# A change to a kernel

A Trainium2 kernel in Tile for eight cores. Each change is traced through the code before it is run; then its result is given, and at the end why.

## The inputs

From the reference program:

~~~python
D_MODEL = 2048
BATCH = 1
SEQ = 128
DEPTH = 2
DEC_BATCH = 1
DEC_SEQ = 512
PAST_LEN = 128
GRID_W = 64
N_HEADS = 16
N_KV_HEADS = 4
HEAD_DIM = 128
GROUP = N_HEADS // N_KV_HEADS
BRANCH = N_HEADS * HEAD_DIM
KV_W = N_KV_HEADS * HEAD_DIM
PROJ_W = 2 * BRANCH + 2 * KV_W
N_MIXERS = 2
N_WINDOW_LAYERS = (DEPTH + 1) // 2
WINDOW = 128
Q_BLOCK = 128
ROPE_THETA = 10000.0
EPS = 1e-6
NEG_INF = -1e30
kernel_name = "hybrid_dit_prefix_window_axial_gqa_step"
_drawn_inputs = setup_float32
def setup_float32(seed: int = 0) -> dict:
    key = jax.random.key(0)
    ks = jax.random.split(key, 14)
    f32 = jnp.float32
    cache_shape = (DEC_BATCH, DEPTH, PAST_LEN, N_KV_HEADS, HEAD_DIM)
    return {
        "x_prompt": jax.random.normal(ks[0], (BATCH, SEQ, D_MODEL), f32),
        "x_sample": jax.random.normal(ks[1], (DEC_BATCH, DEC_SEQ, D_MODEL), f32),
        "c": jax.random.normal(ks[2], (DEC_BATCH, D_MODEL), f32),
        "cache_k": jax.random.normal(ks[3], cache_shape, f32),
        "cache_v": jax.random.normal(ks[4], cache_shape, f32),
        "c_ctx": jax.random.normal(ks[5], (D_MODEL,), f32),
        "norm_g": 1.0 + 0.02 * jax.random.normal(ks[6], (DEPTH, D_MODEL), f32),
        "w_mod": 0.5 * D_MODEL ** -0.5 * jax.random.normal(ks[7], (DEPTH, D_MODEL, 3 * D_MODEL), f32),
        "b_mod": 0.02 * jax.random.normal(ks[8], (DEPTH, 3 * D_MODEL), f32),
        "w_in": D_MODEL ** -0.5 * jax.random.normal(ks[9], (DEPTH, D_MODEL, PROJ_W), f32),
        "q_norm_g": 1.0 + 0.02 * jax.random.normal(ks[10], (DEPTH, HEAD_DIM), f32),
        "k_norm_g": 1.0 + 0.02 * jax.random.normal(ks[11], (DEPTH, HEAD_DIM), f32),
        "sinks": jax.random.normal(ks[12], (N_WINDOW_LAYERS, N_HEADS), f32),
        "w_out": BRANCH ** -0.5 * jax.random.normal(ks[13], (DEPTH, BRANCH, D_MODEL), f32),
    }
def setup_float32(seed=0):
    import zlib
    import numpy as np
    out = dict(_drawn_inputs(seed))
    spreads = {}
    factors = {'cache_k': 5.351,
     'cache_v': 4.281,
     'norm_g': 2.9,
     'q_norm_g': 8.0,
     'k_norm_g': 2.82,
     'sinks': 8.0}
    for name, (base, spread) in spreads.items():
        noise = np.random.default_rng([zlib.crc32(name.encode()), seed]).standard_normal(out[name].shape)
        drawn = base * np.exp(spread * noise) if base else spread * noise
        out[name] = __import__('jax').numpy.asarray(drawn.astype(out[name].dtype))
    for name, factor in factors.items():
        out[name] = (out[name] * factor).astype(out[name].dtype)
    return out
def setup_inputs():
    return {k: jnp.asarray(v).astype(jnp.bfloat16) for k, v in setup_float32(0).items()}
~~~

## The kernel

This version passes the check below. Lines that stand in the diff are not repeated here, as marked.

~~~python
import math
import numpy as np
import ml_dtypes
from concourse import mybir
import concourse.bass as bass
AF = mybir.ActivationFunctionType
ALU = mybir.AluOpType
AX = mybir.AxisListType
BF = mybir.dt.bfloat16
F32 = mybir.dt.float32
HF = mybir.dt.float16
P = 128
NC8 = 8
KT = 16
NCH = 5
EPS = 1e-6
NEG = -1e30
def input_shard_spec():
    r8 = ("core_a", "core_b", "hbm")
    r4 = ("core_a", "core_b")
    return {
        "x_prompt": (None, None, r8),
        "x_sample": (None, None, r8),
        "norm_g": (None, r8),
        "sinks": (None, r8),
        "cache_k": (None, None, None, r4, None),
        "cache_v": (None, None, None, r4, None),
        "w_out": (None, None, r8),
    }
def _consts():
# ... lines 31 to 40 stand in the diff
    nxt = np.where(i[None, :] <= i[:, None], 0.0, NEG)
    m = np.concatenate([ident, prev, nxt], axis=1)
    return np.ascontiguousarray(t.astype(np.float32)), np.ascontiguousarray(m.astype(ml_dtypes.bfloat16))
def kernel(tc, ins, outs):
    nc = tc.nc
    pid = nc.sync.partition_id()
    cs_np, m_np = _consts()
    cs_d = nc.inline_tensor(cs_np, name="rope_tab")
    m_d = nc.inline_tensor(m_np, name="mask_tab")
    def after(ins_, *deps):
        for d in deps:
            tc.add_manual_dep(
                ins_.ins, d.ins.name,
                mybir.DependencyInfo(mybir.DependencyClass.Sync, mybir.DependencyReason.DATA),
                reason="load pacing",
            )
    with (
        tc.sbuf_pool(name="const", bufs=1) as cp,
        tc.sbuf_pool(name="wt", bufs=1) as wp,
        tc.sbuf_pool(name="xch", bufs=1) as xp,
        tc.sbuf_pool(name="act", bufs=1) as ap_,
        tc.sbuf_pool(name="wk", bufs=2) as wk,
        tc.psum_pool(name="ps", bufs=1) as pp,
    ):
        h_all = [xp.tile([P, NC8, 2 * P], HF, name=f"hT_{c}") for c in range(NCH)]
        y_all = [xp.tile([P, NC8, 2 * P], HF, name=f"yT_{c}") for c in range(NCH)]
        hT = [h_all, h_all]
        yT = [y_all, y_all]
        ssq0_all = xp.tile([NC8, NCH * P], F32, name="ssq0_all")
        ssq1_all = [xp.tile([NC8, P], F32, name=f"ssq1_all{c}") for c in range(NCH)]
        kv_all = [xp.tile([P, NC8, 2 * P], BF, name=f"kv_all{l}") for l in range(2)]
        shared = [t[:] for t in h_all + y_all + ssq1_all + kv_all] + [ssq0_all[:]]
# ... lines 73 to 79 stand in the diff
                s = cc.sems[sem_i[0]]
                sem_i[0] += 1
                inc = cc.remote_dma_broadcast_einops(dst, src, remote_sem=s, repeat=pattern)
                cc.wait_inc(s, inc, acquire=[dst])
            xtok = ap_.tile([P, NCH, 256], BF, name="xtok")
            nc.sync.dma_start(out=xtok[:, 0, :], in_=ins["x_prompt"][0])
# ... lines 86 to 96 stand in the diff
                    in_=ins["b_mod"][l].rearrange("(w r) -> w r", w=3)[:, bass.ds(pid * 256, 256)].rearrange(
# ... lines 98 to 163 stand in the diff
            nc.vector.memset(eps2[:, 1:2], 128.0 * EPS)
            nc.vector.memset(eps2[:, 2:3], 1.0)
            idh = cp.tile([P, P], HF, name="idh")
            nc.vector.tensor_copy(idh[:], ident)
            ones_b = cp.tile([P, P], BF, name="ones_b")
            nc.vector.memset(ones_b[:], 1.0)
            ones_f = cp.tile([NC8, P], F32, name="ones_f")
            nc.vector.memset(ones_f[:], 1.0)
            def ps(tag="pj", dt=HF):
                if tag == "pj":
                    return pp.tile([P, 512], F32, name="pj", bufs=2)
                if tag == "S":
                    return pp.tile([P, 1024], F32, name="S", bufs=2)
                if tag == "pt":
                    return pp.tile([P, 1024], dt, name="pt", bufs=1)
                if tag == "o":
                    return pp.tile([P, 512], F32, name="o", bufs=1)
            pt = ps("pt", BF)
            nc.tensor.transpose(pt[:, 0:48], rows[:], ident[0:48, 0:48])
            vec = cp.tile([P, 48], F32, name="vec")
            nc.vector.tensor_copy(vec[:], pt[:, 0:48])
            th_c = cp.tile([P, 32], F32, name="th_c")
            nc.vector.tensor_scalar(th_c[:], vec[:, 0:32], -80.0, None, op0=ALU.max)
            nc.scalar.activation(th_c[:], th_c[:], AF.Exp, scale=-1.0)
            nc.scalar.activation(th_c[:], th_c[:], AF.Ln, bias=eps2[:, 2:3])
            nc.scalar.activation(th_c[:], th_c[:], AF.Exp, scale=-1.0)
            sc = cp.tile([P, KT, 2], HF, name="sc")
            nc.vector.tensor_tensor(
                sc[:].rearrange("p k s -> p s k"), th_c[:].rearrange("p (s k) -> p s k", s=2),
                vec[:, 0:32].rearrange("p (s k) -> p s k", s=2), op=ALU.mult
            )
            x0T = ap_.tile([P, 2, NCH * P], BF, name="x0T")
            for g in range(0, 10, 5):
                pt = ps("pt", BF)
                for j in range(5):
                    nc.tensor.transpose(pt[:, j * P : (j + 1) * P], xtok[:, j, (g // 5) * P : (g // 5 + 1) * P], ident)
                nc.vector.tensor_copy(x0T[:, g // 5, :], pt[:, 0 : 5 * P])
            sq0 = ap_.tile([P, 2, NCH * P], BF, name="sq0")
            for h in range(2):
                nc.scalar.activation(sq0[:, h, :], x0T[:, h, :], AF.Square)
            row0 = cp.tile([1, NCH * P], F32, name="row0")
            for a, b in ((0, 512), (512, 640)):
                pr = ps()
                for h in range(2):
                    nc.tensor.matmul(pr[0:1, 0 : b - a], ones_b[:, 0:1], sq0[:, h, a:b], start=h == 0, stop=h == 1)
# ... lines 209 to 219 stand in the diff
                        )
                n = 2 * len(whichs)
                m = cp.tile([P, n, 2], F32, name=f"mod{l}_{whichs[0]}")
                b0 = 36 + 6 * l + 2 * whichs[0]
                nc.vector.tensor_tensor(
                    m[:], pm[:, 0 : 2 * n].rearrange("p (i s) -> p i s", s=2),
# ... lines 226 to 233 stand in the diff
                    nc.vector.tensor_scalar(a[:, h, :], m[:, 2 + h, :], 1.0, gv, op0=ALU.add, op1=ALU.mult)
                nc.vector.tensor_scalar(a[:], a[:], math.sqrt(2048.0), None, op0=ALU.mult)
                modv[l] = (a, m)
            def mod_gate(l):
                m = mod_gemv(l, (2,))
                return m
            def rs_from(pss, n, name):
                rs = wk.tile([P, n], F32, name=name, bufs=2 if n == P else 1)
                nc.scalar.activation(rs[:], pss, AF.Ln, bias=eps2[:, 0:1])
                nc.scalar.activation(rs[:], rs[:], AF.Exp, scale=-0.5)
                return rs
            def h_own(l, c, xT, rs):
                a, m = modv[l]
                s = 1 if c == 0 else 0
                ho = wk.tile([P, 2, P], HF, name="ho", bufs=3)
# ... lines 249 to 287 stand in the diff
                st["qT"] = [ap_.tile([P, 2, P], HF, name=f"qT{c}") for c in range(NCH)]
                st["sz"] = [ap_.tile([P, 2, P], BF, name=f"sz{c}") for c in range(NCH)]
                st["r3"] = [ap_.tile([P, 4], F32, name=f"r3_{c}") for c in range(NCH)]
                st["nr"] = [ap_.tile([P, 2], F32, name=f"nr_{c}") for c in range(NCH)]
                kT, v = st["kT"], st["v"]
                pt = ps("pt", BF)
                nc.tensor.transpose(pt[:, 0:P], kctx[:, l, :], ident)
                nc.vector.tensor_copy(kT[:, 5, :], pt[:, 0:P])
                last = {}
                def qkv(c):
                    pj = ps()
                    st["pj", c] = pj
                    for k in range(KT):
                        last["qkv", c] = nc.tensor.matmul(
                            pj[:], hT[l][c][:, k // 2, (k % 2) * P : (k % 2 + 1) * P], wq[l][:, k, :],
                            start=k == 0, stop=k == KT - 1,
                        )
                    r3 = st["r3"][c]
                    ss = wk.tile([P, 4], F32, name="ss", bufs=2)
                    junk = wk.tile([P, P], BF, name="junk", bufs=2)
                    for i in range(3):
                        nc.scalar.activation(junk[:], pj[:, i * P : (i + 1) * P], AF.Square, accum_out=ss[:, i : i + 1])
# ... lines 310 to 315 stand in the diff
                        nc.vector.tensor_tensor(
                            qk[:, 0:2, :], pj[:, 0:256].rearrange("p (h d) -> p h d", h=2), g3[:, 0:2, :], op=ALU.mult
                        )
                        nc.vector.scalar_tensor_tensor(
# ... lines 320 to 327 stand in the diff
                        m1 = wk.tile([P, 3, P], F32, name="m1", bufs=2)
                        m2 = wk.tile([P, 3, P], F32, name="m2", bufs=2)
                        nc.vector.tensor_tensor(
                            m1[:], pj[:, 0:384].rearrange("p (h d) -> p h d", h=3), ta[:, b], op=ALU.mult
                        )
                        pv = pj[:, 0:384].rearrange("p (h x f) -> p h x f", h=6, x=2)
                        tv = tb[:, b].rearrange("p h (a x f) -> p (h a) x f", a=2, x=2)
                        mv = m2[:].rearrange("p h (a x f) -> p (h a) x f", a=2, x=2)
                        for x in range(2):
                            nc.vector.tensor_tensor(mv[:, :, x, :], pv[:, :, 1 - x, :], tv[:, :, x, :], op=ALU.mult)
                        nc.vector.tensor_tensor(m1[:, 2, :], m1[:, 2, :], m2[:, 2, :], op=ALU.add)
                        nc.scalar.activation(qk[:, 2, :], m1[:, 2, :], AF.Copy, scale=r3[:, 2:3])
                        nc.vector.tensor_tensor(qk[:, 0:2, :], m1[:, 0:2, :], m2[:, 0:2, :], op=ALU.add)
                    nc.vector.tensor_scalar(st["nr"][c][:], r3[:, 0:2], -1.0, None, op0=ALU.mult)
                def kvout():
                    bcast(kv_all[l][:], st["kvo"][:].rearrange("p a b -> p (a b)"), "R p f -> S p R f")
                    for i in range(2):
                        nc.sync.dma_start(
                            out=outs[2 + i][0, l],
                            in_=kv_all[l][:].rearrange("p (j two) f -> p j two f", two=2)[:, :, 0, i * P : (i + 1) * P],
                        )
                def tr(c):
                    qk = st["qk", c]
                    pt = ps("pt")
                    for i in range(3):
                        nc.tensor.transpose(pt[:, i * P : (i + 1) * P], qk[:, i, :], idh[:])
                    nc.vector.tensor_copy(st["qT"][c][:].rearrange("p h t -> p (h t)"), pt[:, 0:256])
                    nc.vector.tensor_copy(kT[:, c, :], pt[:, 256:384])
                def zproj(c):
                    pj = ps()
                    for h in range(2):
                        for k in range(KT):
                            last["z", c] = nc.tensor.matmul(
                                pj[:, h * P : (h + 1) * P], wz[l][:, k, h * P : (h + 1) * P],
                                hT[l][c][:, k // 2, (k % 2) * P : (k % 2 + 1) * P],
                                start=k == 0, stop=k == KT - 1,
                            )
                    th = wk.tile([P, 2, 256], F32, name="th", bufs=1)
                    nc.vector.tensor_scalar(th[:, 0, :], pj[:, 0:256], -80.0, None, op0=ALU.max)
# ... lines 367 to 375 stand in the diff
                    if l == 0:
                        lo, hi = max(1, c - 1), min(4, c + 1)
                        masks = {}
                        if c - 1 >= 1:
                            masks[c - 1] = mprev
                        if c + 1 <= 4:
                            masks[c + 1] = mnext
                        return list(range(lo, hi + 1)) + [5], masks
                    return [1, 2, 3, 4, 5], {}
                def smax(c, h):
                    slots, masks = keys(c)
                    n = len(slots) * P
                    S = ps("S")
                    q = st["qT"][c][:, h, :]
                    j = 0
                    while j < len(slots):
                        s0 = slots[j]
                        if s0 in masks:
                            nc.tensor.matmul(S[:, j * P : (j + 1) * P], q, kT[:, s0, :], start=True, stop=False)
                            nc.tensor.matmul(S[:, j * P : (j + 1) * P], ident, masks[s0], start=False, stop=True)
                            j += 1
                            continue
                        e = j
                        while e < len(slots) and slots[e] == s0 + (e - j) and slots[e] not in masks and (e // 4) == (j // 4):
                            e += 1
                        nc.tensor.matmul(
                            S[:, j * P : e * P], q, kT[:, s0 : s0 + e - j, :].rearrange("p a b -> p (a b)"),
                            start=True, stop=True,
                        )
                        j = e
                    rm = wk.tile([P, 4], F32, name="rm", bufs=6)
                    nc.vector.reduce_max(rm[:, 0:1], S[:, 0:n], axis=AX.X)
                    if l == 0:
                        nc.vector.tensor_scalar(
                            rm[:, 1:2], rm[:, 0:1], st["nr"][c][:, h : h + 1], nsink[:, h : h + 1], op0=ALU.mult, op1=ALU.min
                        )
                    else:
                        nc.vector.tensor_scalar(rm[:, 1:2], rm[:, 0:1], st["nr"][c][:, h : h + 1], None, op0=ALU.mult)
                    Pm = wk.tile([P, 5 * P], HF, name="Pm", bufs=4)
                    nc.scalar.activation(
                        Pm[:, 0:n], S[:, 0:n], AF.Exp, bias=rm[:, 1:2], scale=st["r3"][c][:, h : h + 1], accum_out=rm[:, 2:3]
# ... lines 417 to 426 stand in the diff
                    if h == 0:
                        st["PT", c] = wk.tile([P, 5, 2, P], HF, name="PT", bufs=2)
                    PT, Pm = st["PT", c], st["Pm", c, h]
                    pt = ps("pt")
                    for j in range(len(slots)):
                        nc.tensor.transpose(pt[:, j * P : (j + 1) * P], Pm[:, j * P : (j + 1) * P], idh[:])
                    src = pt[:, 0:n].rearrange("p (j q) -> p j q", q=P)
                    if h == 0:
                        nc.vector.tensor_copy(PT[:, 0 : len(slots), h, :], src)
                    else:
                        nc.scalar.activation(PT[:, 0 : len(slots), h, :], src, AF.Copy)
                def pv(c):
                    slots, _ = keys(c)
                    PT = st["PT", c]
                    o = ps("o")
                    for j, s0 in enumerate(slots):
                        vv = vctx[:, l, :] if s0 == 5 else v[:, s0, :]
                        nc.tensor.matmul(
                            o[:, 0:256], vv, PT[:, j].rearrange("p h q -> p (h q)"), start=j == 0, stop=j == len(slots) - 1
                        )
# ... lines 447 to 472 stand in the diff
            def O0(c):
                s = 1 if c == 0 else 0
                pj = ps()
                for o in range(2):
                    for k in range(KT):
                        o0["last", c] = nc.tensor.matmul(
                            pj[:, o * P : (o + 1) * P], wo[0][:, k, o * P : (o + 1) * P],
                            yT[0][c][:, k // 2, (k % 2) * P : (k % 2 + 1) * P], start=k == 0, stop=k == KT - 1,
                        )
# ... lines 482 to 492 stand in the diff
                sq = o0["sq", c]
                for o in range(2):
                    nc.tensor.matmul(pr[0:1, 0:P], ones_b[:, 0:1], sq[:, o, :], start=o == 0, stop=o == 1)
                row = wk.tile([1, P], F32, name="row1", bufs=2)
                nc.vector.tensor_copy(row[:], pr[0:1, 0:P])
                bcast(ssq1_all[c][:], row[:], "R p f -> S (R p) f")
            def B0(c):
                pr2 = ps("o")
# ... lines 501 to 550 stand in the diff
                for k in range(KT):
                    nc.tensor.matmul(
                        pj[:, 0:256], yT[1][c][:, k // 2, (k % 2) * P : (k % 2 + 1) * P], wo[1][:, k, :],
                        start=k == 0, stop=k == KT - 1,
                    )
# ... lines 556 to 570 stand in the diff
~~~

## The check

Each version is built for the chip and then run in the instruction-level simulator with its race detector on. The run must end, and the outputs must be finite and agree with the reference within bounds. A version can fail by a data race, a semaphore race, a deadlock, NaN or inf, wrong values, a read of memory that it has not written, or a refusal by the build. The simulator fills memory that was never written with NaN and refuses most reads of bytes that still belong to an earlier tile. Tile gives a tile its slot at its first write; tiles of one tag take their slots in the order in which the code first writes them, while other ready work may be reordered; a deadlock over slots is found when the kernel is built.

## Change 1, to the kernel above

~~~diff
--- before.py
+++ after.py
@@ -31,10 +31,13 @@
     row = np.repeat(np.arange(8), 64).astype(np.float32)
     col = np.tile(np.arange(64), 8).astype(np.float32)
     inv = (np.float32(10000.0) ** (-np.arange(32, dtype=np.float32) / np.float32(32))).astype(np.float32)
-    ang = np.stack([row[:, None] * inv, col[:, None] * inv], axis=1)
-    cos, sin = np.cos(ang), np.sin(ang)
-    t = np.stack([cos, sin, -sin], axis=0)
-    t = t.reshape(3, 4, P, 64).transpose(2, 0, 1, 3).reshape(P, 3 * 4 * 64)
+    rang, cang = row[:, None] * inv, col[:, None] * inv
+    t = np.zeros((P, 3, 5, 32), np.float32)
+    for b in range(4):
+        t[:, 0, b], t[:, 1, b] = np.cos(rang[b * P : (b + 1) * P]), np.sin(rang[b * P : (b + 1) * P])
+    t[:, 0, 4], t[:, 1, 4] = np.cos(cang[:P]), np.sin(cang[:P])
+    t[:, 2] = -t[:, 1]
+    t = t.reshape(P, 480)
     i = np.arange(P)
     ident = np.eye(P, dtype=np.float32)
     prev = np.where(i[None, :] >= i[:, None], 0.0, NEG)
@@ -73,7 +76,12 @@
         nsem = 1 + 2 * NCH + 2 * NCH + NCH + 2 + NCH
         with (
             tc.collective(replica_groups=[list(range(8))], shared_outs=shared, sems=nsem) as cc,
-            tc.manual_schedule(engines={mybir.EngineType.PE}),
+            tc.manual_schedule(
+                engines={
+                    mybir.EngineType.PE, mybir.EngineType.DVE, mybir.EngineType.Activation,
+                    mybir.EngineType.Pool, mybir.EngineType.SP,
+                }
+            ),
         ):
             sem_i = [0]
             def bcast(dst, src, pattern):
@@ -86,11 +94,48 @@
             nc.sync.dma_start(out=xtok[:, 1:5, :], in_=ins["x_sample"][0].rearrange("(b p) c -> p b c", p=P))
             msk = cp.tile([P, 3 * P], BF, name="msk")
             ident, mprev, mnext = msk[:, 0:P], msk[:, P : 2 * P], msk[:, 2 * P : 3 * P]
-            nc.sync.dma_start(out=msk[:], in_=m_d[:, :])
+            nc.scalar.dma_start(out=msk[:], in_=m_d[:, :])
             rows = cp.tile([48, P], BF, name="rows")
-            nc.sync.dma_start(out=rows[0:16, :], in_=ins["c"][0].rearrange("(k p) -> k p", p=P))
-            nc.sync.dma_start(out=rows[16:32, :], in_=ins["c_ctx"].rearrange("(k p) -> k p", p=P))
-            nc.sync.dma_start(out=rows[32:36, :], in_=ins["norm_g"].rearrange("l (h p) -> (l h) p", p=P))
+            nc.scalar.dma_start(out=rows[0:16, :], in_=ins["c"][0].rearrange("(k p) -> k p", p=P))
+            nc.scalar.dma_start(out=rows[16:32, :], in_=ins["c_ctx"].rearrange("(k p) -> k p", p=P))
+            nc.scalar.dma_start(out=rows[32:36, :], in_=ins["norm_g"].rearrange("l (h p) -> (l h) p", p=P))
+            wm = {}
+            wq = [wp.tile([P, KT, 512], BF, name=f"wq{l}") for l in range(2)]
+            wz, wo = {}, {}
+            hist = []
+            def paced(out, in_, depth=3):
+                d = nc.sync.dma_start(out=out, in_=in_)
+                if len(hist) >= depth:
+                    after(d, hist[-depth])
+                hist.append(d)
+            def load_mod(l, whichs, depth=3):
+                src = ins["w_mod"][l].rearrange("(k p) c -> p k c", p=P)
+                if 2 in whichs:
+                    wm[l, 2] = wp.tile([P, KT, 256], BF, name="wm_g")
+                else:
+                    wm[l, 0] = wp.tile([P, KT, 512], BF, name="wm_s")
+                for w in whichs:
+                    for k in range(0, KT, 4):
+                        dst = wm[l, 2][:, k : k + 4, :] if w == 2 else wm[l, 0][:, k : k + 4, w * 256 : (w + 1) * 256]
+                        paced(dst, src[:, k : k + 4, bass.ds(pid * 256 + w * 2048, 256)], depth)
+            def load_wq(l):
+                src = ins["w_in"][l].rearrange("(k p) c -> p k c", p=P)
+                for k in range(0, KT, 4):
+                    r = slice(k, k + 4)
+                    paced(wq[l][:, r, 0:256], src[:, r, bass.ds(pid * 256, 256)])
+                    paced(wq[l][:, r, 256:384], src[:, r, bass.ds((pid // 2) * 128 + 4096, 128)])
+                    paced(wq[l][:, r, 384:512], src[:, r, bass.ds((pid // 2) * 128 + 4608, 128)])
+            def load_wz(l):
+                src = ins["w_in"][l].rearrange("(k p) c -> p k c", p=P)
+                wz[l] = wp.tile([P, KT, 256], BF, name="wz")
+                for k in range(0, KT, 4):
+                    paced(wz[l][:, k : k + 4, :], src[:, k : k + 4, bass.ds(pid * 256 + 2048, 256)])
+            def load_wo(l):
+                src = ins["w_out"][l].rearrange("(k p) c -> p k c", p=P)
+                wo[l] = wp.tile([P, KT, 256], BF, name="wo")
+                for k in range(0, KT, 4):
+                    paced(wo[l][:, k : k + 4, :], src[:, k : k + 4, :])
+            load_mod(0, (0, 1), depth=6)
             for l in range(2):
                 nc.sync.dma_start(
                     out=rows[36 + 6 * l : 42 + 6 * l, :],
@@ -98,66 +143,22 @@
                         "w (h p) -> w h p", p=P
                     ),
                 )
-            wm = {}
-            wq = [wp.tile([P, KT, 512], BF, name=f"wq{l}") for l in range(2)]
-            wz, wo = {}, {}
-            def load_mod(l, whichs, deps=(), step=8, depth=0):
-                hist = []
-                src = ins["w_mod"][l].rearrange("(k p) c -> p k c", p=P)
-                if 2 in whichs:
-                    wm[l, 2] = wp.tile([P, KT, 256], BF, name="wm_g")
-                else:
-                    wm[l, 0] = wp.tile([P, KT, 512], BF, name="wm_s")
-                for w in whichs:
-                    for k in range(0, KT, step):
-                        if w == 2:
-                            dst = wm[l, 2][:, k : k + step, :]
-                        else:
-                            dst = wm[l, 0][:, k : k + step, w * 256 : (w + 1) * 256]
-                        d = nc.sync.dma_start(out=dst, in_=src[:, k : k + step, bass.ds(pid * 256 + w * 2048, 256)])
-                        after(d, *deps)
-                        if depth and len(hist) >= depth:
-                            after(d, hist[-depth])
-                        hist.append(d)
-            def load_win(l, k, n, deps=(), what="qkvz"):
-                src = ins["w_in"][l].rearrange("(k p) c -> p k c", p=P)
-                r = slice(k, k + n)
-                ds = []
-                if "z" in what and l not in wz:
-                    wz[l] = wp.tile([P, KT, 256], BF, name="wz")
-                if "q" in what:
-                    ds.append(nc.sync.dma_start(out=wq[l][:, r, 0:256], in_=src[:, r, bass.ds(pid * 256, 256)]))
-                if "k" in what:
-                    ds.append(nc.sync.dma_start(out=wq[l][:, r, 256:384], in_=src[:, r, bass.ds((pid // 2) * 128 + 4096, 128)]))
-                    ds.append(nc.sync.dma_start(out=wq[l][:, r, 384:512], in_=src[:, r, bass.ds((pid // 2) * 128 + 4608, 128)]))
-                if "z" in what:
-                    ds.append(nc.sync.dma_start(out=wz[l][:, r, :], in_=src[:, r, bass.ds(pid * 256 + 2048, 256)]))
-                for d in ds:
-                    after(d, *deps)
-            def load_wo(l, deps=()):
-                src = ins["w_out"][l].rearrange("(k p) c -> p k c", p=P)
-                wo[l] = wp.tile([P, KT, 256], BF, name="wo")
-                for k in range(0, KT, 8):
-                    d = nc.sync.dma_start(out=wo[l][:, k : k + 8, :], in_=src[:, k : k + 8, :])
-                    after(d, *deps)
-            load_mod(0, (0, 1), step=4, depth=3)
-            for k in range(0, KT, 8):
-                load_win(0, k, 8, what="z")
-            cst = cp.tile([P, 3, 4, 64], F32, name="cst")
+            load_wz(0)
+            cst = cp.tile([P, 3, 5, 32], F32, name="cst")
             gb = [cp.tile([P, 2, P], BF, name=f"gb{l}") for l in range(2)]
             snk = cp.tile([P, 2], BF, name="snk")
             kctx = cp.tile([P, 2, P], BF, name="kctx")
             vctx = cp.tile([P, 2, P], BF, name="vctx")
-            for k in range(0, KT, 4):
-                load_win(0, k, 4, what="qk")
-            nc.sync.dma_start(out=cst[:], in_=cs_d[:, :].rearrange("p (a b c) -> p a b c", a=3, b=4))
-            for l in range(2):
+            def load_small(l):
                 nc.sync.dma_start(out=gb[l][:, 0, :], in_=ins["q_norm_g"][l : l + 1, :].broadcast_to([P, P]))
                 nc.sync.dma_start(out=gb[l][:, 1, :], in_=ins["k_norm_g"][l : l + 1, :].broadcast_to([P, P]))
-            nc.sync.dma_start(out=snk[:], in_=ins["sinks"][0:1, :].broadcast_to([P, 2]))
-            for l in range(2):
                 nc.sync.dma_start(out=kctx[:, l, :], in_=ins["cache_k"][0, l, :, 0, :])
                 nc.sync.dma_start(out=vctx[:, l, :], in_=ins["cache_v"][0, l, :, 0, :])
+            nc.sync.dma_start(out=cst[:], in_=cs_d[:, :].rearrange("p (a b c) -> p a b c", a=3, b=5))
+            nc.sync.dma_start(out=snk[:], in_=ins["sinks"][0:1, :].broadcast_to([P, 2]))
+            load_small(0)
+            load_wq(0)
+            load_small(1)
             nc.scalar.preload_act_table_set("natural_log_exp_and_others")
             eps2 = cp.tile([P, 3], F32, name="eps2")
             nc.vector.memset(eps2[:, 0:1], 2048.0 * EPS)
@@ -209,11 +210,13 @@
                 nc.vector.tensor_copy(row0[:, a:b], pr[0:1, 0 : b - a])
             bcast(ssq0_all[:], row0[:], "R p f -> S (R p) f")
             modv = {}
-            def mod_gemv(l, whichs):
+            def mod_gemv(l, whichs, mid=None):
                 pm = ps("o")
                 for i, (w, h) in enumerate([(w, h) for w in whichs for h in range(2)]):
                     src = wm[l, 2] if w == 2 else wm[l, 0]
                     off = (0 if w == 2 else w * 256) + h * P
+                    if i == 2 and mid is not None:
+                        mid()
                     for k in range(KT):
                         nc.tensor.matmul(
                             pm[:, 2 * i : 2 * i + 2], src[:, k, off : off + P], sc[:, k, :], start=k == 0, stop=k == KT - 1
@@ -226,8 +229,8 @@
                     vec[:, b0 : b0 + n].unsqueeze(2).broadcast_to([P, n, 2]), op=ALU.add,
                 )
                 return m
-            def mod_ss(l):
-                m = mod_gemv(l, (0, 1))
+            def mod_ss(l, mid=None):
+                m = mod_gemv(l, (0, 1), mid)
                 a = cp.tile([P, 2, 2], F32, name=f"a{l}")
                 for h in range(2):
                     gv = vec[:, 32 + 2 * l + h : 33 + 2 * l + h]
@@ -249,39 +252,62 @@
                 for h in range(2):
                     t = wk.tile([P, P], F32, name="ho_t", bufs=2)
                     nc.vector.scalar_tensor_tensor(t[:], xT[:, h, :], a[:, h, s : s + 1], rs, op0=ALU.mult, op1=ALU.mult)
-                    nc.vector.tensor_scalar(ho[:, h, :], t[:], m[:, h, s : s + 1], None, op0=ALU.add)
+                    nc.scalar.activation(ho[:, h, :], t[:], AF.Identity, bias=m[:, h, s : s + 1])
                 bcast(hT[l][c][:], ho[:].rearrange("p a b -> p (a b)"), "R p f -> S p R f")
-            mod_ss(0)
+            def rsb():
+                for a, b in ((0, 512), (512, 640)):
+                    pr = ps()
+                    nc.tensor.matmul(pr[:, 0 : b - a], ones_f[:], ssq0_all[:, a:b], start=True, stop=True)
+                    rsb0.append(rs_from(pr[:, 0 : b - a], b - a, "rs1" if a else "rs0"))
             rsb0 = []
-            for a, b in ((0, 512), (512, 640)):
-                pr = ps()
-                nc.tensor.matmul(pr[:, 0 : b - a], ones_f[:], ssq0_all[:, a:b], start=True, stop=True)
-                rsb0.append(rs_from(pr[:, 0 : b - a], b - a, "rs1" if a else "rs0"))
+            mod_ss(0, mid=rsb)
+            warm = ps("S")
+            for i in range(10):
+                nc.tensor.matmul(warm[:, 0:512], wm[0, 0][:, i, 0:P], wm[0, 0][:, i, :], start=True, stop=True)
             for c in range(NCH):
                 rs = rsb0[0][:, c * P : (c + 1) * P] if c < 4 else rsb0[1][:, 0:P]
                 h_own(0, c, x0T[:, :, c * P : (c + 1) * P], rs)
+            pend = [[], []]
+            fill = []
+            def defer(fn):
+                pend[1].append(fn)
+            def flush():
+                pend[0], old = [], pend[0]
+                for fn in old:
+                    fn()
+                pend[0], pend[1] = pend[1], []
             def tables(l):
                 g3 = cp.tile([P, 3, P], F32, name=f"g3_{l}")
-                for i in range(2):
-                    nc.gpsimd.tensor_copy(g3[:, i, :], gb[l][:, 0, :])
-                nc.gpsimd.tensor_scalar(g3[:, 2, :], gb[l][:, 1, :], math.sqrt(128.0), None, op0=ALU.mult)
                 ta = cp.tile([P, 4, 3, P], F32, name="ta")
                 tb = cp.tile([P, 4, 3, P], F32, name="tb")
+                ops = []
+                def gains():
+                    nc.vector.tensor_copy(g3[:, 0:2, :], gb[l][:, 0:1, :].broadcast_to([P, 2, P]))
+                    nc.vector.tensor_scalar(g3[:, 2, :], gb[l][:, 1, :], math.sqrt(128.0), None, op0=ALU.mult)
+                ops.append(gains)
                 gv = g3[:].rearrange("p h (a x f) -> p h a x f", a=2, x=2)
-                for blk in range(4):
-                    tav = ta[:, blk].rearrange("p h (a x f) -> p h a x f", a=2, x=2)
-                    tbv = tb[:, blk].rearrange("p h (a x f) -> p h a x f", a=2, x=2)
+                def piece(dst, which, a, x, gx):
+                    dv = dst[:].rearrange("p b h (a x f) -> p b h a x f", a=2, x=2)[:, :, :, a, x, :]
+                    t = cst[:, which, 0:4, :] if a == 0 else cst[:, which, 4:5, :].broadcast_to([P, 4, 32])
+                    t = t.unsqueeze(2).broadcast_to([P, 4, 3, 32])
+                    g = gv[:, :, a, gx, :].unsqueeze(1).broadcast_to([P, 4, 3, 32])
+                    nc.vector.tensor_tensor(dv, t, g, op=ALU.mult)
+                for a in range(2):
                     for x in range(2):
-                        for dst, which, gx in ((tav, 0, x), (tbv, 2 if x == 0 else 1, 1 - x)):
-                            cv = cst[:, which, blk, :].rearrange("p (a f) -> p a f", a=2).unsqueeze(1).broadcast_to([P, 3, 2, 32])
-                            nc.gpsimd.tensor_tensor(dst[:, :, :, x, :], cv, gv[:, :, :, gx, :], op=ALU.mult)
-                return g3, ta, tb
+                        ops.append(lambda a=a, x=x: piece(ta, 0, a, x, x))
+                        ops.append(lambda a=a, x=x: piece(tb, 2 if x == 0 else 1, a, x, 1 - x))
+                return g3, ta, tb, ops
             nsink = cp.tile([P, 2], F32, name="nsink")
             sinkf = cp.tile([P, 2], F32, name="sinkf")
             nc.vector.tensor_copy(sinkf[:], snk[:])
             nc.vector.tensor_scalar(nsink[:], snk[:], -1.0, None, op0=ALU.mult)
             def layer_attn_in(l):
-                g3, ta, tb = tables(l)
+                g3, ta, tb, tops = tables(l)
+                if l == 0:
+                    for f in tops:
+                        f()
+                else:
+                    fill.extend(tops)
                 st = {}
                 st["kT"] = ap_.tile([P, 6, P], HF, name="kT")
                 st["v"] = ap_.tile([P, 5, P], HF, name="v")
@@ -310,6 +336,8 @@
                     nc.scalar.activation(ss[:, 0:3], ss[:, 0:3], AF.Ln, bias=eps2[:, 1:2])
                     nc.scalar.activation(r3[:, 0:3], ss[:, 0:3], AF.Exp, scale=-0.5)
                     nc.scalar.activation(v[:, c, :], pj[:, 384:512], AF.Copy)
+                    while fill:
+                        fill.pop(0)()
                     qk = wk.tile([P, 3, P], HF, name="qk", bufs=3)
                     st["qk", c] = qk
                     if c == 0:
@@ -320,8 +348,8 @@
                             qk[:, 2, :], pj[:, 256:384], r3[:, 2:3], g3[:, 2, :], op0=ALU.mult, op1=ALU.mult
                         )
                         kvo = wk.tile([P, 2, P], BF, name="kvo", bufs=1)
-                        nc.gpsimd.tensor_copy(kvo[:, 0, :], qk[:, 2, :])
-                        nc.gpsimd.tensor_copy(kvo[:, 1, :], v[:, c, :])
+                        nc.scalar.activation(kvo[:, 0, :], qk[:, 2, :], AF.Copy)
+                        nc.scalar.activation(kvo[:, 1, :], v[:, c, :], AF.Copy)
                         st["kvo"] = kvo
                     else:
                         b = c - 1
@@ -367,9 +395,9 @@
                     nc.scalar.activation(th[:, 1, :], th[:, 0, :], AF.Exp, scale=-1.0)
                     nc.scalar.activation(th[:, 1, :], th[:, 1, :], AF.Ln, bias=eps2[:, 2:3])
                     nc.scalar.activation(th[:, 1, :], th[:, 1, :], AF.Exp, scale=-1.0)
-                    nc.gpsimd.tensor_tensor(
+                    defer(lambda: nc.vector.tensor_tensor(
                         st["sz"][c][:].rearrange("p h t -> p (h t)"), th[:, 1, :], th[:, 0, :], op=ALU.mult
-                    )
+                    ))
                 def keys(c):
                     if c == 0:
                         return [0], {}
@@ -417,10 +445,13 @@
                     )
                     if l == 0:
                         nc.scalar.activation(rm[:, 3:4], sinkf[:, h : h + 1], AF.Exp, bias=rm[:, 1:2])
-                        nc.gpsimd.tensor_tensor(rm[:, 2:3], rm[:, 2:3], rm[:, 3:4], op=ALU.add)
-                    nc.vector.reciprocal(rm[:, 3:4], rm[:, 2:3])
-                    nc.gpsimd.tensor_scalar(Pm[:, 0:n], Pm[:, 0:n], rm[:, 3:4], None, op0=ALU.mult)
                     st["Pm", c, h] = Pm
+                    def norm():
+                        if l == 0:
+                            nc.vector.tensor_tensor(rm[:, 2:3], rm[:, 2:3], rm[:, 3:4], op=ALU.add)
+                        nc.vector.reciprocal(rm[:, 3:4], rm[:, 2:3])
+                        nc.vector.tensor_scalar(Pm[:, 0:n], Pm[:, 0:n], rm[:, 3:4], None, op0=ALU.mult)
+                    defer(norm)
                 def ptr(c, h):
                     slots, _ = keys(c)
                     n = len(slots) * P
@@ -447,26 +478,10 @@
                     yo = wk.tile([P, 256], HF, name="yo", bufs=3)
                     nc.vector.tensor_tensor(yo[:], o[:, 0:256], st["sz"][c][:].rearrange("p h t -> p (h t)"), op=ALU.mult)
                     bcast(yT[l][c][:], yo[:], "R p f -> S p R f")
-                def run(text):
-                    for tok in text.split():
-                        f, a = tok[0], [int(x) for x in tok[1:]]
-                        {"Q": qkv, "T": tr, "Z": zproj, "S": smax, "X": ptr, "V": pv}[f](*a)
-                return run, kvout, last
-            run, kvout, last = layer_attn_in(0)
-            run("Z0 Z1 Z2 Z3 Z4 Q0 Q1 T0 S00 S01")
-            load_mod(0, (2,), deps=[last["z", 4]])
-            load_wo(0, deps=[last["z", 4]])
-            load_mod(1, (0, 1), deps=[last["qkv", 0]])
-            run("Q2 T1 X00 X01 V0")
-            kvout()
-            run("Q3 T2 S10 S11")
-            for k in range(0, KT, 4):
-                load_win(1, k, 4, what="z" if k == 99 else "qk", deps=[last["qkv", 2 if k < 8 else 3]])
-            run("Q4 T3 X10 S20 X11 V1 S21")
-            gate0 = mod_gate(0)
-            run("T4 X20 S30 X21 V2 S31")
-            mod_ss(1)
-            run("X30 S40 X31 V3 S41")
+                return {"q": qkv, "t": tr, "z": zproj, "s": smax, "x": ptr, "v": pv, "k": kvout}
+            lay = {0: layer_attn_in(0)}
+            gates = {}
+            gateb = []
             x1T = ap_.tile([P, 2, NCH * P], F32, name="x1T")
             x1b = ap_.tile([P, 2, NCH * P], HF, name="sq0")
             o0 = {}
@@ -482,11 +497,11 @@
                 cs = slice(c * P, (c + 1) * P)
                 for o in range(2):
                     nc.vector.scalar_tensor_tensor(
-                        x1T[:, o, cs], pj[:, o * P : (o + 1) * P], gate0[:, o, s : s + 1], x0T[:, o, cs], op0=ALU.mult, op1=ALU.add
+                        x1T[:, o, cs], pj[:, o * P : (o + 1) * P], gates[0][:, o, s : s + 1], x0T[:, o, cs], op0=ALU.mult, op1=ALU.add
                     )
                 sq = wk.tile([P, 2, P], BF, name="sq1", bufs=2)
                 nc.scalar.activation(sq[:], x1T[:, :, cs], AF.Square)
-                nc.gpsimd.tensor_copy(x1b[:, :, cs], x1T[:, :, cs])
+                defer(lambda: nc.scalar.activation(x1b[:, :, cs], x1T[:, :, cs], AF.Copy))
                 o0["sq", c] = sq
             def R0(c):
                 pr = ps("o")
@@ -501,50 +516,24 @@
                 nc.tensor.matmul(pr2[:, 0:P], ones_f[:], ssq1_all[c][:], start=True, stop=True)
                 rs = rs_from(pr2[:, 0:P], P, "rs1")
                 h_own(1, c, x1T[:, :, c * P : (c + 1) * P], rs[:])
-            O0(0)
-            run("X40")
-            O0(1)
-            R0(0)
-            run("X41 V4")
-            O0(2)
-            R0(1)
-            B0(0)
-            for k in range(0, KT, 8):
-                load_win(1, k, 8, what="z", deps=[last["z", 4]])
-            load_mod(1, (2,), deps=[o0["last", 0]])
-            O0(3)
-            R0(2)
-            B0(1)
-            O0(4)
-            R0(3)
-            B0(2)
-            load_wo(1)
-            run, kvout, last = layer_attn_in(1)
-            run("Q0")
-            R0(4)
-            B0(3)
-            run("Q1 T0")
-            B0(4)
-            run("Q2 T1 S00 S01 Z0 Q3 T2 X00 X01 V0")
-            kvout()
-            gate1 = mod_gate(1)
-            run("Q4 T3 Z1 T4 S10")
-            gateb = []
-            for s in range(2):
-                pg = ps("o")
-                for h in range(2):
-                    dg = wk.tile([P, P], HF, name="dg", bufs=2)
-                    nc.vector.tensor_scalar(dg[:], ident, gate1[:, h, s : s + 1], None, op0=ALU.mult)
-                    nc.tensor.matmul(pg[:, h * P : (h + 1) * P], ones_b[:], dg[:], start=True, stop=True)
-                gt = cp.tile([P, 256], F32, name=f"gateb{s}")
-                nc.vector.tensor_copy(gt[:], pg[:, 0:256])
-                gateb.append(gt)
-            x1tok = ap_.tile([P, NCH, 256], HF, name="xtok")
-            for c in range(NCH):
+            def gateB():
+                for s in range(2):
+                    pg = ps("o")
+                    for h in range(2):
+                        dg = wk.tile([P, P], HF, name="dg", bufs=2)
+                        nc.vector.tensor_scalar(dg[:], ident, gates[1][:, h, s : s + 1], None, op0=ALU.mult)
+                        nc.tensor.matmul(pg[:, h * P : (h + 1) * P], ones_b[:], dg[:], start=True, stop=True)
+                    gt = cp.tile([P, 256], F32, name=f"gateb{s}")
+                    nc.vector.tensor_copy(gt[:], pg[:, 0:256])
+                    gateb.append(gt)
+            x1tok = {}
+            def X1(c):
+                if not x1tok:
+                    x1tok[0] = ap_.tile([P, NCH, 256], HF, name="xtok")
                 pt = ps("pt")
                 for h in range(2):
                     nc.tensor.transpose(pt[:, h * P : (h + 1) * P], x1b[:, h, c * P : (c + 1) * P], idh[:])
-                nc.vector.tensor_copy(x1tok[:, c, :], pt[:, 0:256])
+                nc.vector.tensor_copy(x1tok[0][:, c, :], pt[:, 0:256])
             def O1(c):
                 s = 1 if c == 0 else 0
                 pj = ps()
@@ -556,15 +545,31 @@
                 t = wk.tile([P, 256], F32, name="ot", bufs=2)
                 nc.vector.tensor_tensor(t[:], pj[:, 0:256], gateb[s][:], op=ALU.mult)
                 oo = wk.tile([P, 256], BF, name="oo", bufs=2)
-                nc.vector.tensor_tensor(oo[:], t[:], x1tok[:, c, :], op=ALU.add)
+                nc.vector.tensor_tensor(oo[:], t[:], x1tok[0][:, c, :], op=ALU.add)
                 bcast(h_all[c][:].bitcast(BF), oo[:], "R p f -> S p R f")
                 dst = outs[0][0] if c == 0 else outs[1][0, (c - 1) * P : c * P, :]
                 nc.sync.dma_start(out=dst, in_=h_all[c][:].bitcast(BF).rearrange("p r f -> p (r f)"))
-            run("S11 Z2 X10 S20 X11 V1 S21 Z3 X20 S30 X21 V2 S31 Z4 X30 S40 X31 V3 S41")
-            O1(0)
-            run("X40")
-            O1(1)
-            run("X41 V4")
-            O1(2)
-            O1(3)
-            O1(4)
+            def gate(l):
+                gates[l] = mod_gate(l)
+            glob = {
+                "o": O0, "r": R0, "b": B0, "O": O1, "m": lambda: mod_ss(1), "g": gate, "Y": gateB, "I": X1,
+                "A": lambda: load_mod(0, (2,)), "B": lambda: load_wo(0), "C": lambda: load_mod(1, (0, 1)),
+                "D": lambda: load_wq(1), "E": lambda: load_wz(1), "F": lambda: load_mod(1, (2,)), "G": lambda: load_wo(1),
+            }
+            def run(text):
+                for tok in text.split():
+                    f, a = tok[0], [int(x) for x in tok[1:]]
+                    if f in glob:
+                        glob[f](*a)
+                    elif f == "N":
+                        lay[1] = layer_attn_in(1)
+                    elif f.islower():
+                        lay[0][f](*a)
+                    else:
+                        lay[1][f.lower()](*a)
+                    if f not in "ABCDEFG":
+                        flush()
+            run("z0 z1 z2 z3 z4 q0 q1 t0 s00 s01 A B C q2 t1 x00 x01 v0 D q3 t2 g0 s10 s11 q4 t3 x10 x11 v1 E F k s20 s21 t4")
+            run("m x20 x21 v2 s30 s31 o0 x30 x31 v3 s40 s41 o1 r0 x40 x41 v4 b0 o2 r1 b1 o3 r2 N Q0 o4 r3 b2 G Q1 r4 b3")
+            run("T0 S00 S01 b4 Q2 T1 X00 X01 V0 Z0 Q3 T2 Z1 K g1 Q4 T3 Z2 T4 S10 S11 Y I0 I1 I2 I3 I4 Z3")
+            run("X10 S20 X11 V1 S21 Z4 X20 S30 X21 V2 S31 O0 X30 S40 X31 V3 S41 O1 X40 X41 V4 O2 O3 O4")
~~~

### Trace

1. Hunks, in order.
 - `_consts`: the rope table becomes [P, 480], holding row angles for four blocks and one shared column-angle block.
 - `manual_schedule`: now lists PE, DVE, Activation, Pool and SP instead of PE only.
 - Loads: `msk` and part of `rows` move to `nc.scalar`. New `paced`, `load_mod`, `load_wq`, `load_wz`, `load_wo`; tags wm_s, wm_g, wz, wo, wq0/1. `cst` is [P,3,5,32].
 - `mod_gemv`/`mod_ss`: gain `mid`; `rsb` runs at i == 2; ten `warm` matmuls go into tag S.
 - `h_own`: the second operation moves to ACT Identity.
 - `defer`/`flush`: new `pend` lists.
 - `tables`: moves to DVE as a list of closures; `fill` is emptied inside `qkv`.
 - `kvo` goes to ACT; `sz` becomes a deferred DVE multiply; `norm` is deferred to DVE; the `x1b` copy becomes a deferred ACT copy.
 - `gateB`, `X1` and `gate` become functions; one token string replaces the calls, with a changed order.

2. Table. `t.reshape(P, 480)` matches `"p (a b c) -> p a b c", a=3, b=5`, since 3*5*32 = 480. For block b, token n = b*128 + p has row n // 64 and column n % 64. `rang[b * P : (b + 1) * P]` gives the rows, and `cang[:P]` gives columns 0..63 twice, the same for every block. In `piece`, a == 0 takes `0:4` and a == 1 broadcasts `4:5`; both views reach [P,4,3,32]. tb takes -sin for x == 0 and sin for x == 1, as before. This closes on the values.

3. Semaphores. `nsem = 1 + 2*5 + 2*5 + 5 + 2 + 5` = 33. Broadcasts: row0 1, h 5 per layer, y 5 per layer, ssq1 5, kv 2, final 5, so 33. The count closes.

4. Weight slots. `load_mod(1, (0, 1))` (C) reuses wm_s after `mod_ss(0)` and `warm`, both emitted earlier. E reuses wz after z0..z4. F reuses wm_g after g0, and "g0 ... E F" holds. G reuses wo after o4, and "o4 r3 b2 G" holds. B's wo is the first of its tag. Every earlier reader of these slots precedes the new load in code order, so SP does not wait on something behind it here.

5. `flush` by hand. Start: pend = [[], []]. Token z0 appends f0 to pend[1]. The flush after z0 takes `old` = [], runs nothing, then `pend[0], pend[1] = pend[1], []` gives pend[0] = [f0]. Token z1 runs its body and appends f1 to pend[1]; the flush after z1 has old = [f0] and runs f0. A deferred operation is therefore emitted after the whole body of the next token that is not A..G.

6. Deferred `norm`. s00's norm is emitted after s01, and s01's after q2 (A B C do not flush); x00 comes after t1. s11's is emitted after q4, before x10. s31's is emitted after o0, before x30. s41's is emitted after o1, before x40. In layer 1, S01's is emitted after b4, S11's after Y, and S41's after O1. Each precedes its transpose. `Pm` has 4 buffers and `rm` 6; at most two heads wait for `norm` at once, and at most two for their transposes, so these slots hold.

7. Does the deferred `sz` multiply keep its input? `th = wk.tile([P, 2, 256], F32, name="th", bufs=1)` has one slot. Within `zproj(c)`, `nc.vector.tensor_scalar(th[:, 0, :], pj[:, 0:256], -80.0, None, op0=ALU.max)` is the first write on DVE, three ACT operations fill `th[:, 1, :]`, and the last reader is the deferred `nc.vector.tensor_tensor(... th[:, 1, :], th[:, 0, :] ...)`.

8. The string begins "z0 z1 z2 z3 z4". DVE emission: max into th(z0); then, in z1's body, max into th(z1); then, at z1's flush, the multiply reading th(z0). th(z1) needs the one slot at its first write. That slot is free only after every accessor of th(z0), the multiply among them. The multiply stands behind the max of z1 on DVE.

9. Could the multiply be moved ahead? Previously only PE was manually scheduled and the multiply was on Pool, emitted inside the same `zproj`. Now `mybir.EngineType.DVE` is in the manual list, so DVE keeps the code's order, and the max of z1 cannot be passed. The cycle is: max(z1) waits for the slot of th(z0), the slot waits for multiply(z0), and multiply(z0) waits in DVE order behind max(z1). Reordering would not help either, as tiles of one tag are first written in code order and the old tile's reader comes later in code. It repeats at z2, z3 and z4. The finding holds on every schedule and is of the kind met while the build places slots.

10. Other single-buffer tags with deferred readers: `x1b` is one long-lived tile named sq0; its lambda reads `x1T`, also long-lived. o4's copy is emitted after r3, before I0. No cycle. `cs` and `th` are locals of each call, so the closures bind the right objects.

11. Layer 1 order. The old text had "S00 S01 Z0 Q3 T2 X00 X01 V0"; the new one has "X00 X01 V0 Z0 Q3". `pv(0)` executes `nc.vector.tensor_tensor(yo[:], o[:, 0:256], st["sz"][c]...)`, while layer 1's fresh `sz0` is written only by Z0's deferred multiply, emitted after Q3. So V0 reads a tile with no earlier write under that name. This is a second certain fault: a read of bytes that still belong to an earlier tile. Z1, Z2, Z3 and Z4 come before V1, V2, V3 and V4 with their flushes in between, so only column block 0 is affected.

12. `fill` in layer 1: N extends it and Q0 empties it before Q0's products, so `g3`, `ta`, `tb` are written in time. `gates[0]` is set at g0 before o0, `gates[1]` at g1 before Y, and `gateb` and `x1tok` before O0. `rsb0` is filled through `mid` before `h_own`, as its list is bound before `mod_ss(0, mid=rsb)`. These close.

13. Weighing. Two faults are certain: the `th` slot cycle at the second token, and layer 1's V0 reading `sz0` before Z0. The first stands at the front of the token string and is found when slots are placed; the second would show in the simulator, unless tracing itself objects to a read before a write, which the printed lines do not settle. The forecast is a deadlock over the single `th` slot at build, with V0's read of `sz0` behind it.

Verdict before the run: it deadlocks (chance of passing: 2 in 100).

### Result

The version deadlocked.

~~~text
concourse.bass_interp.DeadlockException: Deadlock detected!
Tile wz_963 (needed by I-964, InstDMACopy from kernel.py::107) is waiting for a slot of tag 'wz' (without tag= or offset=, a tile's tag is its name) of pool 'wt' (bufs=1); all of that tag's slots are held by wz_159.
Tile th_495 (needed by I-496, InstTensorScalarPtr from kernel.py::394) is waiting for a slot of tag 'th' (without tag= or offset=, a tile's tag is its name) of pool 'wk' (bufs=1); all of that tag's slots are held by th_457.
Tile pj_540 (needed by I-541, InstMatmult from kernel.py::388) is waiting for a slot of tag 'pj' (without tag= or offset=, a tile's tag is its name) of pool 'ps' (bufs=2); all of that tag's slots are held by pj_462, pj_501.
If the tiles on a line above must be live at the same time, raise bufs= for their tag or give some of them another tag.
Core 0, ins I-497, InstActivation from kernel.py::395 deadlocked waiting for instruction I-496, InstTensorScalarPtr from kernel.py::394 to complete in instruction I-497
Core 0, ins I-498, InstActivation from kernel.py::396 deadlocked waiting for instruction I-497, InstActivation from kernel.py::395 to complete in instruction I-498
Core 0, ins I-499, InstActivation from kernel.py::397 deadlocked waiting for instruction I-498, InstActivation from kernel.py::396 to complete in instruction I-499
Core 0, ins I-500, InstTensorTensor from kernel.py::398 deadlocked waiting for instruction I-496, InstTensorScalarPtr from kernel.py::394 to start in instruction I-500
Core 0, ins I-535, InstTensorScalarPtr from kernel.py::394 deadlocked waiting for instruction I-496, InstTensorScalarPtr from kernel.py::394 to start in instruction I-535
Core 0, ins I-535, InstTensorScalarPtr from kernel.py::394 deadlocked waiting for instruction I-500, InstTensorTensor from kernel.py::398 to start in instruction I-535
[cut]
~~~

## Trying a fix

Steps 8 and 9 found it: th_495 waits at I-496 for the `bufs=1` slot held by th_457; the wz and pj lines follow. The pending multiply must precede the next max, without more SBUF. Step 11's V0 before Z0 is mended too.

~~~diff
--- before.py
+++ after.py
@@ -391,4 +391,5 @@
                                 start=k == 0, stop=k == KT - 1,
                             )
+                    flush()
                     th = wk.tile([P, 2, 256], F32, name="th", bufs=1)
                     nc.vector.tensor_scalar(th[:, 0, :], pj[:, 0:256], -80.0, None, op0=ALU.max)
@@ -572,4 +573,4 @@
             run("z0 z1 z2 z3 z4 q0 q1 t0 s00 s01 A B C q2 t1 x00 x01 v0 D q3 t2 g0 s10 s11 q4 t3 x10 x11 v1 E F k s20 s21 t4")
             run("m x20 x21 v2 s30 s31 o0 x30 x31 v3 s40 s41 o1 r0 x40 x41 v4 b0 o2 r1 b1 o3 r2 N Q0 o4 r3 b2 G Q1 r4 b3")
-            run("T0 S00 S01 b4 Q2 T1 X00 X01 V0 Z0 Q3 T2 Z1 K g1 Q4 T3 Z2 T4 S10 S11 Y I0 I1 I2 I3 I4 Z3")
+            run("T0 S00 S01 b4 Q2 T1 Z0 X00 X01 V0 Q3 T2 Z1 K g1 Q4 T3 Z2 T4 S10 S11 Y I0 I1 I2 I3 I4 Z3")
             run("X10 S20 X11 V1 S21 Z4 X20 S30 X21 V2 S31 O0 X30 S40 X31 V3 S41 O1 X40 X41 V4 O2 O3 O4")
~~~

At z1 the early `flush()` emits z0's multiply before max(z1), so the slot frees on operations already in DVE order. Pending work only moves earlier, after its inputs, and z1's own multiply still waits for the next token. Z0's multiply now comes at X00's flush, before V0. No tile or semaphore is added. The remaining risk is a fault hidden behind the deadlock in left-out lines or among the five manually ordered engines. Chance of passing: 82 in 100.

The patched version passed the check.

The check now passes, not run on a chip. That bears out the cycle over `th`, but not step 11's fault: no run tested the token move alone. The patch cures the cycle: the multiply that frees the slot now comes before the next max. It gives up part of the deferral: DVE meets each pending `sz` multiply before the next max, and in Z4 S21's `norm` too. "must" in the cause holds only while `bufs=1` stays.

## Why change 1 failed

The rule is in the message: a tile waits while its tag's slots are all held. That the releasing reader cannot pass the waiting write is printed too: I-500, the multiply of line 398, waits for I-496, the max of line 394, to start. The code gives the reason: `flush` emits the multiply later, and `manual_schedule` lists DVE.

The earlier passing kernel also had `bufs=1`, but its multiply ran undeferred on Pool inside `zproj`, before the next max in code order, and DVE was not manually scheduled.

On a chip. The build stops while the instructions are being ordered, so no program exists and nothing reaches a chip.

The trace in hindsight. The forecast was right and its cause is the real one. Steps 7 to 9 decided it.

Step 9 is false in "Reordering would not help either": the multiply is not the first write of a `th` tile. By the check's rule that other ready work may be reordered, a DVE left unlisted could issue it first (not run).

The recounts hold: 33 semaphores, a 480-wide table, and each `norm` ahead of its transpose.

Step 11's second fault, V0 reading layer 1's `sz0` before Z0, follows from the token string, but no run showed it. The patched version lacks it: it has "T1 Z0 X00 X01 V0", and Z0's multiply is emitted after X00. No deciding step rested on a left-out line.

To carry over. When a tile's last reader is deferred past the next call that first writes a tile of the same tag, and their engine is put under manual order, count how many tiles are live at that first write and compare with `bufs`.
